# A change to a kernel

A Trainium2 kernel in raw Bass. Each change is traced through the code before it is run; then its result is given, and at the end why.

## The inputs

From the reference program:

~~~python
D_MODEL = 1024
BATCH = 1
SEQ = 512
DEPTH = 2
DEC_BATCH = 8
DEC_SEQ = 1
PAST_LEN = 1024
PAGE_SIZE = 128
N_EVEN = (DEPTH + 1) // 2
N_ODD = DEPTH // 2
POOL_WIDTH = D_MODEL // 2
POOL_GROUPS = 4
POOL_GROUP_DIM = POOL_WIDTH // POOL_GROUPS
POOL_WINDOWS = (2, 4, 8, 16)
POOL_STATE = max(POOL_WINDOWS) - 1
RET_HEADS = 4
RET_QK_DIM = 64
RET_V_DIM = (D_MODEL - POOL_WIDTH) // RET_HEADS
RET_CHUNK = 128
ROPE_BASE = 10000.0
RET_QK = RET_HEADS * RET_QK_DIM
RET_V = RET_HEADS * RET_V_DIM
AB_IN = POOL_WIDTH + 2 * RET_QK + 2 * RET_V
FOX_HEADS = 16
FOX_HEAD_DIM = D_MODEL // FOX_HEADS
FOX_BLOCK = 128
FOX_IN = 3 * D_MODEL + FOX_HEADS
N_MEM = 256
MEM_HEADS = 4
MEM_HEAD_DIM = D_MODEL // MEM_HEADS
N_GROUPS = 4
EXPERTS_PER_GROUP = 4
N_EXPERTS = N_GROUPS * EXPERTS_PER_GROUP
EXPERT_HIDDEN = D_MODEL // 4
TOP_K_FINE = 2
DEEPNORM_ALPHA = (2 * DEPTH) ** 0.25
DEEPNORM_BETA = (8 * DEPTH) ** -0.25
LN_EPS = 1e-5
kernel_name = 'hybrid_pool_retention_fox_hmoe_step'
~~~

The reference program's inputs, by name, type and shape:

~~~text
x_prompt: float32 [1, 512, 1024]
x_sample: float32 [8, 1, 1024]
mem_prompt: float32 [1, 256, 1024]
state_pool: float32 [1, 8, 15, 512]
state_ret: float32 [1, 8, 4, 64, 128]
cache_fox_k: float32 [1, 80, 128, 16, 64]
cache_fox_v: float32 [1, 80, 128, 16, 64]
cache_fox_logf: float32 [1, 80, 128, 16]
cache_mem_k: float32 [2, 8, 256, 4, 256]
cache_mem_v: float32 [2, 8, 256, 4, 256]
page_table: int32 [8, 8]
ln_g: float32 [2, 3, 1024]
ln_b: float32 [2, 3, 1024]
ab_w_in: float32 [1, 1024, 2048]
pool_w: float32 [1, 4, 128, 128]
pool_scale: float32 [1, 512]
ret_gn_g: float32 [1, 512]
ab_w_o: float32 [1, 1024, 1024]
fox_w_in: float32 [1, 1024, 3088]
fox_b_f: float32 [1, 16]
fox_w_o: float32 [1, 1024, 1024]
mem_wq: float32 [2, 1024, 1024]
mem_wkv: float32 [2, 1024, 2048]
mem_wo: float32 [2, 1024, 1024]
moe_w_gc: float32 [2, 1024, 4]
moe_b_gc: float32 [2, 4]
moe_w_gf: float32 [2, 4, 1024, 4]
moe_b_gf: float32 [2, 4, 4]
moe_w_up: float32 [2, 16, 1024, 256]
moe_w_gate: float32 [2, 16, 1024, 256]
moe_w_down: float32 [2, 16, 256, 1024]
~~~

## The kernel

This version passes the check below. Parts that the changes do not touch are left out, as marked.

~~~python
from contextlib import ExitStack
import numpy as np
import concourse.bass as bass
from concourse import mybir
P = 128
D = 1024
KT = D // P
SEQ = 512
NS = 8
T = SEQ + NS
HALF = T // 2
NCH = SEQ // P
# ... lines 13 to 27 left out
PHASES = [("ab_in", 16, "wide"), ("kv0", 16, "mem"), ("ab_o", 8, "halved"), ("mq0", 8, "halved"), ("mo0", 8, "halved"),
          ("kv1", 16, "late"), ("fox_in", 24, "seven"), ("fox_o", 8, "halved"), ("mq1", 8, "halved"), ("mo1", 8, "halved")]
def groups_of(kind, tiles):
    if kind == "late":
        return [(m, 0) for m in range(EARLY, tiles)]
# ... lines 33 to 39 stand in the diff
def evac_engine(name, m, h):
    if name in ("kv0", "kv1") or name == "ab_in" and m >= 12:
# ... lines 42 to 48 stand in the diff
    return name == "kv0" or name == "ab_in" and pos >= 24
BESIDE = [("ab_in", pos) for pos in range(24, 32)] + [("kv0", pos) for pos in range(16)]
class Projections:
    def __init__(self):
        self.start, self.block0, self.seq = {}, {}, []
        nb = 0
        for name, tiles, kind in PHASES:
            self.start[name], self.block0[name] = len(self.seq), nb
            self.seq += [(name, m, h) for m, h in groups_of(kind, tiles)]
            nb += tiles // 2
        self.blocks = nb
        self.bank, self.prev, last = [], [], {}
# ... lines 61 to 67 stand in the diff
            last[b] = g
        first = self.block0["kv1"]
        self.slot = [None if first <= n < first + EARLY // 2 else n % RING for n in range(nb)]
        self.count = []
        n = {"A": 0, "V": 0}
        for name, m, h in self.seq:
            e = evac_engine(name, m, h)
            n[e] += 1
            self.count.append((e, n[e]))
    def groups(self, name):
        s = self.start[name]
        return [(g, m, h) for g, (nm, m, h) in enumerate(self.seq) if nm == name]
# ... lines 80 to 98 left out
        self.start, self.count = {}, []
# ... lines 100 to 108 left out
ROUTER = {"router_acc": ("parts0", "parts1", "logits", "ranks", "rows"),
          "router_out": ("coarse", "fine", "masks", "gate", "onehots0", "onehots1", "rows", "scales", "overflow"),
          "router_act": ("parts0", "parts1", "coarse", "fine", "gates")}
def ln_parts(q, part=1):
    return q + 1 + q // 4 + (part if q % 4 == 3 else 0) if q >= 0 else 0
PROJ = Projections()
# ... lines 115 to 117 left out
    def put(name, a):
        a = np.asarray(a, np.float32)
        full = np.zeros((P, a.shape[1]), np.float32)
        full[:a.shape[0]] = a
        at[name] = (sum(x.shape[1] for x in c), a.shape[1])
        c.append(full)
# ... lines 124 to 136 left out
    pos = np.concatenate([np.arange(SEQ), np.full(NS, 1024)]).astype(f)
# ... lines 138 to 181 left out
def build(nc, a, o):
# ... lines 183 to 190 left out
    with ctx:
# ... lines 192 to 194 left out
        def S(name):
            if name not in sems:
                sems[name] = ctx.enter_context(nc.semaphore(name))
            return sems[name]
        W = sb("W", [P, 8, 2048])
        X = sb("X", [P, KT, T])
        BIG = sb("BIG", [P, 2 * KT * T])
        O = sb("O", [P, KT, T])
        TMP = sb("TMP", [P, KT, T])
        TOK = sb("TOK", [P, NT * D])
        MKV = sb("MKV", [P, 4 * D])
        CS = sb("CS", [P, CONST.shape[1]])
        PRM = sb("PRM", [P, 104])
        EX = sb("EX", [P, 1040])
# ... lines 209 to 217 left out
        def bank(i, n=1):
            return PS[:, i * 512:(i + n) * 512]
# ... lines 220 to 222 left out
        def view(t, start, *dims):
            n = int(np.prod(dims))
            flat = t[:, start:start + n]
            if len(dims) == 1:
                return flat
            names = "abcd"[:len(dims)]
            return flat.rearrange(f"p ({' '.join(names)}) -> p {' '.join(names)}", **dict(zip(names[1:], dims[1:])))
        def bc(ap, axis, n):
            return ap.unsqueeze(axis).to_broadcast(list(ap.shape[:axis]) + [n] + list(ap.shape[axis:]))
        TMPF = TMP[:, :, :].rearrange("p a b -> p (a b)")
        OF = O[:, :, :].rearrange("p a b -> p (a b)")
        HT_ = view(BIG, 0, 16, T)
# ... lines 235 to 237 left out
        U = view(TMPF, 0, 4, 536)
        ROPE_T = view(TMPF, 2144, 2, HALF)
        QDEC = view(TMPF, 2664, 2, SEQ)
        W1 = view(MKV, 0, 4, 536)
        W2 = view(MKV, 2144, 3, 536)
# ... lines 243 to 305 left out
        def page(quad, j):
            slot = (4, 6, 0)[quad] + j // 2
# ... lines 308 to 310 left out
        Wl = [W[:, s, :].rearrange("p (k n) -> p k n", k=KT) for s in range(6)]
# ... lines 312 to 315 left out
        def routed(l, name, step):
            steps = ROUTER[name]
            return S(name), len(steps) * l + steps.index(step) + 1
        def wait_evac(eng, count):
            e, n = count
            eng.wait_ge(S("proj_A" if e == "A" else "proj_V"), n)
        def wait_out(eng, name, half=None, tiles=range(24)):
            av, vv = PROJ.out(name, half, tiles)
            if av:
                eng.wait_ge(S("proj_A"), av)
            if vv:
                eng.wait_ge(S("proj_V"), vv)
        def wait_tr(eng, name, i=None):
            n = dict((x[0], x[1]) for x in TRANSPOSES)[name]
            last = {}
            for j in range(n if i is None else i + 1):
                e, c = TR.out(name, j)
# ... lines 333 to 347 stand in the diff
        KV_IN = view(BIG, 4096, KT, NMEM)
        KV_W = [view(BIG, at, KT, BW) for at in (0, 2048, 6144)]
        KV_BANK = (3, 0, 1, 3, 0, 1)
        KV_OUT = [view(MKV, NMEM * g, NMEM) for g in range(4)] + [EX[:, NMEM * g:NMEM * (g + 1)] for g in range(2)]
# ... lines 352 to 357 left out
        def arrived(n):
            s_ = PROJ.slot[n]
            c = sum(1 for k in range(n + 1) if PROJ.slot[k] == s_)
            return S(f"w_in{s_}"), 16 * c
# ... lines 362 to 383 left out
        def _(sp):
            def load(n):
                name = [p[0] for p in PHASES if PROJ.block0[p[0]] <= n][-1]
                prev = PROJ.before(n)
                if prev is not None:
                    if n >= FIRST1 and prev < FIRST1:
                        sp.wait_ge(*gu_done(0, FIXED - 2))
                    else:
                        sp.wait_ge(S("proj_acc"), PROJ.released(prev))
                s_, _ = arrived(n)
                sp.dma_start(W[:, PROJ.slot[n], :], w_src[name][n - PROJ.block0[name]]).then_inc(s_, 16)
# ... lines 395 to 404 left out
            def value_quad(i):
                if i >= 3:
                    sp.wait_ge(S("pv"), i - 2)
                elif i == 2:
                    sp.wait_ge(S("proj_acc"), max(PROJ.released(n) for n in range(FOX_IN, FOX_IN + 12) if PROJ.slot[n] < 2))
# ... lines 410 to 415 left out
            def memory_values(l, s_):
                for j in range(4):
                    dst = sample(j).rearrange("p (c n) -> p c n", c=2)
                    sp.dma_start(dst, a["cache_mem_v"][l, 4 * s_ + j].rearrange("(c p) n -> p c n", p=P)).then_inc(S("samples"), 16)
            def fixed_gu(l, r):
                for part in range(4):
                    if r == 0:
                        sp.wait_ge(S("proj_acc"), PROJ.released(PROJ.block0[f"mo{l}"] + part))
                    sp.dma_start(GU_FIXED[r % 2][part], a["moe_w_gu"][l, part // 2, 2 * r + part % 2]).then_inc(S(f"fixed_gu{r % 2}"), 16)
            def fixed_dn(l, r):
                for part in range(2):
                    sp.dma_start(DN_FIXED[part], a["moe_w_down"][l, 2 * r + part]).then_inc(S("fixed_dn"), 16)
            for l in range(2):
                if l == 0:
                    half = KT // 2 * BW
                    sp.dma_start(X[:, 0:4, 0:HALF], a["x"][:, 0, 0:4]).then_inc(S("ld_first"), 16)
                    sp.dma_start(W[:, 0, 0:half], w_src["ab_in"][0][:, 0:half]).then_inc(S("ld_first"), 16)
                    sp.dma_start(X[:, 4:8, 0:HALF], a["x"][:, 0, 4:8]).then_inc(S("ld_x0"), 16)
                    sp.dma_start(W[:, 0, half:2 * half], w_src["ab_in"][0][:, half:2 * half]).then_inc(S("w_in0"), 16)
                    sp.dma_start(X[:, :, HALF:T], a["x"][:, 1]).then_inc(S("ld_x1"), 16)
# ... lines 436 to 507 left out
            for dst, src in ((LNG, a["ln_g"]), (LNB, a["ln_b"])):
                sp.dma_start(dst, src[1, 2:3, :].to_broadcast([P, D])).then_inc(S("ld_ln"), 16)
# ... lines 510 to 515 left out
        def _(pe):
            def mm(out, lhsT, rhs, start=True, stop=True, **kw):
                return nc.tensor.matmul(out, lhsT, rhs, start=start, stop=stop, **kw)
            def group(name, pos, src, n=HALF):
                g, m, h = PROJ.groups(name)[pos]
                if g:
                    pe.wait_ge(*arrived(PROJ.block0[name] + m // 2))
                else:
                    pe.wait_ge(S("ld_first"), 32)
                if PROJ.prev[g] is not None:
                    wait_evac(pe, PROJ.count[PROJ.prev[g]])
                w = Wl[PROJ.slot[PROJ.block0[name] + m // 2]]
                b = bank(PROJ.bank[g])
                for k in range(KT):
                    if g == 0 and k == KT // 2:
                        pe.wait_ge(S("ld_x0"), 16)
# ... lines 532 to 537 left out
                last.then_inc(S("proj_acc"), 1)
            def proj(name, src, ready, hooks={}, n=HALF, until=None):
                for pos, (g, m, h) in list(enumerate(PROJ.groups(name)))[:until]:
                    ready(m, h, pos)
# ... lines 542 to 550 stand in the diff
                        last = mm(out, lhs[:, k, :], rhs[:, k, :], start and k == 0, k == 3, skip_group_check=True)
                    return last
# ... lines 553 to 577 stand in the diff
            done = [0]
            def beside(n):
                for name, pos in BESIDE[done[0]:done[0] + n]:
                    if name == "ab_in":
# ... lines 582 to 632 left out
            def windows():
# ... lines 634 to 638 left out
            def rotate(r):
                wait_out(pe, "ab_in", r % 2, [4 + r // 2])
                if r >= 2:
                    pe.wait_ge(S("rope_used"), r - 1)
                mm(bank(6 + r % 2)[:, 0:HALF], cst("rot"), HT_[:, r // 2, (r % 2) * HALF:(r % 2 + 1) * HALF]).then_inc(S("rope_acc"), 1)
            def mix_pool(g):
                pe.wait_ge(S("pool_diff"), 1)
                for u in (2 * g, 2 * g + 1):
                    if u >= 2:
                        pe.wait_ge(S("pool_out"), u - 1)
                    mm(bank(4 + u % 2)[:, 0:HALF], POOLW[:, u // 2, :], DIFF[:, u // 2, (u % 2) * HALF:(u % 2 + 1) * HALF]).then_inc(S("pool_acc"), 1)
            def key_rows(c):
                if c == 0:
                    pe.wait_ge(S("pool_out"), 8)
                    pe.wait_ge(S("rope_out"), 8)
                transposes("ab_k", c, [(f * P, HT_[:, 2 + f, c * P:(c + 1) * P]) for f in range(2)])
            def value_rows(c):
                transposes("ab_v", c, [(f * P, HT_[:, 4 + f, c * P:(c + 1) * P]) for f in range(4)])
            def both(*steps):
# ... lines 658 to 668 stand in the diff
            value_rows(1)
            beside(1)
# ... lines 671 to 673 left out
            transposes("ab_s", 0, [(f * P, HT_[:, 2 + f, SEQ:T]) for f in range(2)])
            transposes("ab_s", 1, [(f * P, HT_[:, 4 + f, SEQ:T]) for f in range(4)])
# ... lines 676 to 738 left out
            for l in range(2):
                if l == 1:
                    proj("kv1", MEMT[1], lambda m, h, pos: pe.wait_ge(S("ld_mem"), 48 + 8 * EARLY) if pos == 0 else None,
# ... lines 742 to 768 left out
                    def new_logits():
                        wait_out(pe, "fox_in", None, range(16))
                        pe.wait_ge(S("qk_out"), 1)
                        for s_ in range(2):
                            for f in range(KT):
                                for j in range(4):
                                    b = 4 * s_ + j
                                    mm(bank(4)[32 * j:32 * j + 16, s_:s_ + 1], QBLK[:, b, f * 16:(f + 1) * 16], HT_[:, 8 + f, SEQ + b:SEQ + b + 1],
                                       f == 0, f == KT - 1)
                        for j in range(4):
                            last = mm(bank(4)[32 * j:32 * j + 16, 2:4], ident16[:, 0:16], FZ[:, SEQ + j:T:4])
# ... lines 780 to 787 stand in the diff
                    to_rows("fv", TMP, range(NCH))
                    for g in range(2):
                        transposes("fvs", g, [(f * P, TMP[:, 4 * g + f, SEQ:T]) for f in range(4)])
# ... lines 791 to 845 left out
                    hooks = {2: lambda: (flip_pages(0), flip_pages(1)), 4: lambda: (flip_pages(2), flip_pages(3)),
# ... lines 847 to 926 left out
                hooks = {1: lambda: sample_keys(0), 9: lambda: sample_keys(1), 13: flip_sample}
# ... lines 928 to 950 left out
                def early_keys(n):
                    if l == 1:
                        return
                    for u in range(halves[0], halves[0] + n):
                        g, part = divmod(u, 2)
# ... lines 956 to 1053 left out
        def _(dve):
            V = nc.vector
            steps = [0]
            def link(ins):
                steps[0] += 1
                ins.then_inc(S("dve_step"), 1)
                dve.wait_ge(S("dve_step"), steps[0])
            def evac(name, put, hooks={}, until=None):
                for pos, (g, m, h) in list(enumerate(PROJ.groups(name)))[:until]:
                    if evac_engine(name, m, h) == "V":
                        dve.wait_ge(S("proj_acc"), g + 1)
# ... lines 1065 to 1070 stand in the diff
            def ln_cent(q, h, name):
                x = X[:, :, h * HALF:(h + 1) * HALF]
                wait_out(dve, name, h)
# ... lines 1074 to 1077 left out
                V.tensor_tensor(x, x, bc(bank(6)[:, 0:HALF], 1, KT), ALU.subtract).then_inc(S("ln_cent"), 1)
# ... lines 1079 to 1085 left out
            def ln_last_cent(q):
                dve.wait_ge(S("ln_mean"), q + 1)
                for a in range(2):
                    x = X[:, 4 * a:4 * a + 4, HALF:T]
                    V.tensor_tensor(x, x, bc(bank(6)[:, 0:HALF], 1, 4), ALU.subtract).then_inc(S("ln_cent"), 1)
# ... lines 1091 to 1109 left out
            def ln_sum_squares(q, h):
                dve.wait_ge(S("ln_sq"), ln_parts(q))
                V.tensor_reduce(XSUM, TMP[:, :, h * HALF:(h + 1) * HALF].rearrange("p k n -> p n k"), AX.X, ALU.add).then_inc(S("ln_sum"), 1)
# ... lines 1113 to 1132 left out
            def spread_queries():
                wait_out(dve, "fox_in", None, range(8))
# ... lines 1135 to 1143 left out
            def forget_log():
                dve.wait_ge(S("f_ln"), 2)
                V.scalar_tensor_tensor(FZ, FZ, 0.0, FA, ALU.min, ALU.subtract).then_inc(S("logf"), 1)
# ... lines 1147 to 1159 left out
            def past_logits(n):
                s_, g = divmod(n, 2)
                dve.wait_ge(S("qk"), 4 * (n + 1))
                V.scalar_tensor_tensor(LGX[:, s_, g * 512:(g + 1) * 512], bank(4 + n), 0.125, CUM[:, s_, g * 512:(g + 1) * 512],
                                       ALU.mult, ALU.subtract).then_inc(S("qk_out"), 1)
# ... lines 1165 to 1168 left out
            def past_max():
# ... lines 1170 to 1175 left out
                V.tensor_tensor(DN, LNEW, MX, ALU.subtract).then_inc(S("s_max"), 1)
# ... lines 1177 to 1194 left out
            def spread_queries_m(l):
                wait_out(dve, f"mq{l}")
                V.tensor_copy(QM[:, :, 0:32:9], HT_[:, 0:8:2, SEQ:T].rearrange("p f b -> p b f"))
                V.tensor_copy(QM[:, :, 4:32:9], HT_[:, 1:8:2, SEQ:T].rearrange("p f b -> p b f")).then_inc(S("qm"), 1)
# ... lines 1199 to 1211 left out
                put_sample(bank(6), s_)
            V.memset(bank(0, 8), 0.0).then_inc(S("ps_zero"), 1)
# ... lines 1214 to 1222 stand in the diff
                dve.wait_ge(S("ld_const"), 16)
                V.tensor_copy(IDENT_B, ident)
# ... lines 1225 to 1247 stand in the diff
                dve.wait_ge(S("rope_acc"), r + 1)
                wait_out(dve, "ab_in", r % 2, [4 + r // 2])
                V.tensor_tensor(ROPE_T[:, r % 2, :], bank(6 + r % 2)[:, 0:HALF], cst("sin")[:, hc], ALU.mult).then_inc(S("rope_used"), 1)
                link(V.tensor_tensor(x, x, cst("cos")[:, hc], ALU.mult))
                dve.wait_ge(S("rope_used"), r + 1)
                V.tensor_tensor(x, x, ROPE_T[:, r % 2, :], ALU.add).then_inc(S("rope_out"), 1)
            def key_rows(c):
# ... lines 1255 to 1260 stand in the diff
                    V.tensor_tensor(QDEC[:, q, :].rearrange("p (c i) -> p c i", c=NCH), HT_[:, q, 0:SEQ].rearrange("p (c i) -> p c i", c=NCH),
                                           bc(cst("qdec")[:, q * P:(q + 1) * P], 1, NCH), ALU.mult)
                for odd in range(2):
# ... lines 1264 to 1272 stand in the diff
                dve.wait_ge(S("ret_sc"), c + 1)
                for odd in range(2):
# ... lines 1275 to 1295 left out
            for u in range(9):
                if u < 8:
                    x = RO[:, u // 2, (u % 2) * HALF:(u % 2 + 1) * HALF]
                    dve.wait_ge(S("hn_mean"), u + 1)
                    V.tensor_tensor(x, x, bank(4 + u % 2)[:, 0:HALF], ALU.subtract).then_inc(S("hn_cent"), 1)
                if u >= 1:
# ... lines 1302 to 1307 left out
                    V.scalar_tensor_tensor(x, x, PRM[:, 100 + v // 2:101 + v // 2], HT_[:, 8 + v // 2, (v % 2) * HALF:(v % 2 + 1) * HALF],
                                           ALU.mult, ALU.mult).then_inc(S("hn_out"), 1)
            evac("ab_o", residual, ln_hooks(0, "ab_o", 0, 8, 10, 12))
# ... lines 1311 to 1376 stand in the diff
                    for v in range(34):
                        if v < 32:
# ... lines 1379 to 1446 left out
                V.tensor_tensor(CE, C4, bc(CM, 2, 4), ALU.subtract).then_inc(S("router_out"), 1)
# ... lines 1448 to 1454 left out
                V.tensor_tensor(F2, F2, F1, ALU.subtract).then_inc(S("router_out"), 1)
# ... lines 1456 to 1504 left out
                for c in range(2):
                    part = slice(c * NT, (c + 1) * NT)
# ... lines 1507 to 1579 left out
                def row(n, k):
                    t = ORDER[n]
                    w = P if t < NCH else NS
                    return SM[0:w, 720 + 4 * t + k:721 + 4 * t + k]
                def add_second(n):
# ... lines 1585 to 1589 left out
                    V.tensor_scalar(row(n, 1), row(n, 0), -1.0 / D, None, ALU.mult).then_inc(S("z_mv"), 1)
# ... lines 1591 to 1593 left out
                def scale_rows(n):
# ... lines 1595 to 1600 left out
                    V.scalar_tensor_tensor(z, z, row(n, 2), LNB[0:w, :], ALU.mult, ALU.add).then_inc(S("z_rows"), 1)
# ... lines 1602 to 1609 left out
        def _(act):
            A = nc.scalar
            def copy(out, in_, scale=None):
                if scale is None:
                    return A.activation(out, in_, ACT.Copy)
                return A.activation(out, in_, ACT.Copy, scale=scale)
            def put_out(name, pos, put):
                g, m, h = PROJ.groups(name)[pos]
                if evac_engine(name, m, h) == "A":
                    act.wait_ge(S("proj_acc"), g + 1)
                    put(m, h, bank(PROJ.bank[g])).then_inc(S("proj_A"), 1)
            def evac(name, put, hooks={}, until=None):
                for pos in range(len(PROJ.groups(name)))[:until]:
                    put_out(name, pos, put)
                    if pos in hooks:
                        hooks[pos]()
# ... lines 1626 to 1636 left out
            def ln_square(q, h):
                act.wait_ge(S("ln_cent"), ln_parts(q))
                A.activation(TMP[:, :, h * HALF:(h + 1) * HALF], X[:, :, h * HALF:(h + 1) * HALF], ACT.Square).then_inc(S("ln_sq"), 1)
            def ln_last_square(q):
                for a in range(2):
                    act.wait_ge(S("ln_cent"), ln_parts(q, a))
                    A.activation(TMP[:, 4 * a:4 * a + 4, HALF:T], X[:, 4 * a:4 * a + 4, HALF:T], ACT.Square).then_inc(S("ln_sq"), 1)
            def ln_last_finish(q, between):
                act.wait_ge(S("ln_var"), q + 1)
                act.wait_ge(S("ln_norm"), ln_parts(q - 1))
                A.activation(SD, bank(7)[:, 0:HALF], ACT.Sqrt, bias=cst("eps")).then_inc(S("ln_sd"), 1)
                between()
                p0 = (q // 4 * 3 + 1) * KT
                for k in range(5):
                    act.wait_ge(S("ln_norm"), ln_parts(q, k // 4))
                    x = X[:, k, HALF:T]
                    A.activation(x, x, ACT.Identity, scale=PRM[:, p0 + k:p0 + k + 1], bias=PRM[:, 48 + p0 + k:49 + p0 + k]).then_inc(S("ln_out"), 1)
            def ln_finish(q, h, between=None):
# ... lines 1655 to 1657 left out
                A.activation(SD, bank(7)[:, 0:HALF], ACT.Sqrt, bias=cst("eps")).then_inc(S("ln_sd"), 1)
# ... lines 1659 to 1661 left out
                p0 = ((q // 4) * 3 + (q % 4) // 2) * KT
                for k in range(KT):
                    x = X[:, k, h * HALF:(h + 1) * HALF]
# ... lines 1665 to 1670 stand in the diff
            totals = {}
            act.wait_ge(S("ld_x1"), 16)
            act.dma_start(PRM[:, :], a["prm"]).then_inc(S("ld_prm"), 16)
            act.dma_start(STATE_POOL, a["state_pool"][0].rearrange("b t c -> (b t) c")).then_inc(S("ld_pool"), 16)
            act.dma_start(W[:, 7, 0:512], a["pool_w"]).then_inc(S("ld_pool"), 16)
# ... lines 1676 to 1683 left out
            def put_abin(m, h, src):
# ... lines 1685 to 1687 left out
            def load_memory():
                act.dma_start(MEMT[0], a["mem"]).then_inc(S("ld_mem"), 16)
            def store_pool():
                wait_out(act, "ab_in", None, range(4))
                store(o["pool_new"], U[:, :, 16 + SEQ - 15:16 + T], "st_early")
            def mix_pool(g):
                act.wait_ge(S("ld_prm"), 64)
                for u in (2 * g, 2 * g + 1):
                    act.wait_ge(S("pool_acc"), u + 1)
                    A.activation(O[:, u // 2, (u % 2) * HALF:(u % 2 + 1) * HALF], bank(4 + u % 2)[:, 0:HALF], ACT.Copy,
# ... lines 1698 to 1705 stand in the diff
            beside(1)
            value_rows(2)
            value_rows(3)
            beside(1)
            tr("ab_s", 0, lambda src: copy(KVS[0:NS, 0:256], src[0:NS, 0:256], 0.125))
            tr("ab_s", 1, lambda src: copy(KVS[0:NS, 256:768], src[0:NS, :]))
            for c in range(NCH):
                beside(1)
                act.wait_ge(S("ret_o"), c + 1)
                for odd in range(2):
                    copy(RO[:, odd::2, c * P:(c + 1) * P], bank(7 - 4 * odd)[:, 0:256].rearrange("p (h i) -> p h i", h=2)).then_inc(S("ret_o_out"), 1)
# ... lines 1717 to 1723 left out
            for odd in range(2):
                copy(RO[:, odd::2, SEQ:T], bank(3)[:, 0:4 * NS].rearrange("p (h b o) -> p h b o", h=2, o=2)[:, :, :, odd]).then_inc(S("rs_o_out"), 1)
            beside(2)
            for u in range(8):
# ... lines 1728 to 1732 left out
                A.activation(HN[:, u % 2, 0, :], RO[:, u // 2, (u % 2) * HALF:(u % 2 + 1) * HALF], ACT.Square).then_inc(S("hn_sq"), 1)
                beside(1)
                act.wait_ge(S("hn_var"), u + 1)
                A.activation(HN[:, u % 2, 1, :], bank(6 + u % 2)[:, 0:HALF], ACT.Sqrt, bias=cst("eps")).then_inc(S("hn_sd"), 1)
# ... lines 1737 to 1739 left out
            for l in range(2):
                qi = 4 * l
                if l == 1:
                    def forget():
                        act.wait_ge(S("ld_prm"), 64)
                        for h in range(2):
                            act.wait_ge(S("f_acc"), h + 1)
                            A.activation(FZ[:, h * HALF:(h + 1) * HALF], bank(6 + h)[0:16, 0:HALF], ACT.Identity, bias=BF).then_inc(S("fz"), 1)
                    def forget_exp():
                        act.wait_ge(S("f_abs"), 1)
                        A.activation(FA, FA, ACT.Exp, scale=-1.0).then_inc(S("f_ln"), 1)
                        act.wait_ge(S("f_ln"), 1)
                        A.activation(FA, FA, ACT.Ln, bias=cst("one")[0:16, :]).then_inc(S("f_ln"), 1)
                    def forget_rows():
                        act.wait_ge(S("logf_rows"), 1)
                        copy(LROW[:, 0:NCH, :], bank(6)[:, 0:64].rearrange("p (t h) -> p t h", t=NCH))
                        copy(LROW[0:NS, NCH, :], bank(6)[0:NS, 64:80]).then_inc(S("logf_out"), 1)
                        act.wait_ge(S("logf_out"), 1)
                        store(o["logf"][0:SEQ].rearrange("(t p) h -> p t h", p=P), LROW[:, 0:NCH, :], "st_logf")
                        store(o["logf"][SEQ:T], LROW[0:NS, NCH, :], "st_logf")
                    def put_fox(m, h, src):
# ... lines 1761 to 1772 stand in the diff
                        if b == 2:
                            forget_rows()
                    act.wait_ge(S("c_parts"), 1)
                    act.dma_start(C3[32:48, :], C_MID).then_inc(S("ld_c3"), 16)
                    act.dma_start(C3[64:80, :], C_LOW).then_inc(S("ld_c3"), 16)
                    wait_out(act, "fox_in")
                    store(o["fox_k"], HT_[:, 8:16, :], "st_fk")
# ... lines 1780 to 1788 left out
                    def past_exp(s_):
                        act.wait_ge(S("s_max"), 2)
                        A.activation(LGX[:, s_, :], LGX[:, s_, :], ACT.Exp, bias=SQ[:, 3, s_:s_ + 1], accum_out=SQ[:, 5, s_:s_ + 1]).then_inc(S("s_weights"), 1)
                    def new_exp():
                        act.wait_ge(S("s_max"), 2)
                        A.activation(SQ[:, 6, :], SQ[:, 4, :], ACT.Exp).then_inc(S("s_weights"), 1)
                    def put_flipped(g):
                        act.wait_ge(S("st_fvs"), 16)
                        act.wait_ge(S("s_turn"), g + 2)
                        copy(PTX[:, g // 2, (g % 2) * 4:(g % 2) * 4 + 4, :], bank(2 + g % 2).rearrange("p (c r) -> p c r", c=4)).then_inc(S("s_turned"), 1)
# ... lines 1799 to 1841 left out
                def put_flipped_m():
                    act.wait_ge(S("s_turn"), 5 * l + 1)
                    copy(PTM, bank(3).rearrange("p (s c r) -> p s c r", s=2, c=2)).then_inc(S("s_turned"), 1)
                for u in range(19):
# ... lines 1846 to 1851 left out
                    if u >= 3:
# ... lines 1853 to 1857 left out
                        copy(MPT[:, h % 2, :, qt * P:(qt + 1) * P], bank(4 + v % 2)[:, 0:256].rearrange("p (k i) -> p k i", k=2)).then_inc(S("ma_te"), 1)
# ... lines 1859 to 2006 left out
        def _(pool):
# ... lines 2008 to 2028 left out
                def link(ins):
                    gate_steps[0] += 1
                    ins.then_inc(S("gate_step"), 1)
                    pool.wait_ge(S("gate_step"), gate_steps[0])
# ... lines 2033 to 2163 left out
~~~

## The check

Each version is built for the chip and then run in the instruction-level simulator with its race detector on. The run must end, and the outputs must be finite and agree with the reference within bounds. A version can fail by a data race, a semaphore race, a deadlock, NaN or inf, wrong values, a read of memory that it has not written, or a refusal by the build. The simulator fills memory that was never written with NaN and refuses most reads of bytes that still belong to an earlier tile. The race detector takes semaphore waits and drains, with what follows from them, as order. Queue order serves between TensorE's matmuls and transposes, except in the row-tile case below; on another engine it does not order a compute instruction's write after an earlier compute instruction's read, whatever the distance. It also counts as data races, when nothing orders them, two engines on one PSUM bank and 32-partition quadrant, reads included; two matmuls from different row tiles of one tiling mode into one bank and quadrant; and two Pool instructions in which different Q7 cores both read or both write the same 16 partitions, the cores being counted from each operand's start partition. A wait on an engine's compute instruction covers its earlier compute instructions. Most reads of SBUF or PSUM bytes last written under another tensor's name are refused, padding included.

## Change 1, to the kernel above

~~~diff
--- before.py
+++ after.py
@@ -33,7 +33,8 @@
     if kind == "seven":
         return [(0, 0), (0, 1), (1, 0), (1, 1)] + [(2 * b + m, h) for b in range(1, tiles // 2) for m, h in ((0, 0), (1, 1), (1, 0), (0, 1))]
     if kind == "wide":
-        return [(m, h) for m in range(tiles) for h in range(2)]
+        ends = [[(m, h) for m in tile for h in range(2)] for tile in (range(2), range(12, tiles))]
+        return ends[0] + [(2 * b + m, h) for b in range(1, 6) for m, h in ((0, 0), (1, 1), (1, 0), (0, 1))] + ends[1]
     if kind == "halved":
         return [(m, h) for h in range(2) for m in range(tiles)]
     return [(m, 0) for m in range(tiles)]
@@ -42,7 +43,7 @@
         return "A"
     if name in ("ab_o", "mo0", "mo1", "fox_o"):
         return "V"
-    if name == "fox_in" and m >= 2:
+    if name in ("ab_in", "fox_in") and m >= 2:
         return "A" if (m % 2, h) == (0, 0) else "V"
     return "A" if (m + h) % 2 == 0 else "V"
 def beside_retention(name, pos):
@@ -61,7 +62,7 @@
         for g, (name, m, h) in enumerate(self.seq):
             pos = g - self.start[name]
             b = pos % 2 if beside_retention(name, pos) else pos % 4
-            if name == "fox_in" and pos >= 4:
+            if name == "fox_in" and pos >= 4 or name == "ab_in" and 4 <= pos < 24:
                 b = (3 * (pos // 4 % 2), 2, 1, 2)[pos % 4]
             self.bank.append(b)
             self.prev.append(last.get(b))
@@ -333,15 +334,21 @@
                 last[e] = c
             for e, c in last.items():
                 eng.wait_ge(S("tr_" + e), c)
-        XT_ = view(TOK, 0, 3, 4, HALF)
-        TX1, TX2, TX3, TX4 = XT_[:, 0], XT_[:, 1], XT_[:, 2], view(MKV, 0, 4, HALF)
-        S1, S2, S3, S4 = [view(MKV, 4 * HALF + 512 * j, 4, P) for j in range(4)]
-        P1S, U2S, U3S = [view(MKV, 4 * HALF + 2048 + HALF * j, HALF) for j in range(3)]
+        def x_sums(start, fourth):
+            x = view(TOK, start, 3, 4, HALF)
+            return x[:, 0], x[:, 1], x[:, 2], fourth
+        X_SUMS = {"ab_in": x_sums(1024, view(W[:, 7, 512:2048], 0, 4, HALF)), "fox_in": x_sums(0, view(MKV, 0, 4, HALF))}
+        W_SUMS = {"ab_in": [view(W[:, 5, :], 512 * j, 4, P) for j in range(4)],
+                  "fox_in": [view(MKV, 4 * HALF + 512 * j, 4, P) for j in range(4)]}
+        PARTIAL = {"ab_in": [view(EX, HALF * j, HALF) for j in range(3)],
+                   "fox_in": [view(MKV, 4 * HALF + 2048 + HALF * j, HALF) for j in range(3)]}
         X11, X12 = X[:, 0:4, 0:HALF], X[:, 0:4, HALF:T]
         X21, X22 = X[:, 4:8, 0:HALF], X[:, 4:8, HALF:T]
-        SEVEN = range(1, 12)
-        def quarters(b):
-            w = Wl[PROJ.slot[PROJ.block0["fox_in"] + b]]
+        SEVEN = {"ab_in": range(1, 6), "fox_in": range(1, 12)}
+        def nth(name, b):
+            return b + (len(SEVEN["ab_in"]) if name == "fox_in" else 0)
+        def quarters(name, b):
+            w = Wl[PROJ.slot[PROJ.block0[name] + b]]
             return w[:, 0:4, 0:P], w[:, 4:8, 0:P], w[:, 0:4, P:2 * P], w[:, 4:8, P:2 * P]
         block = ctx.enter_context(nc.Block())
         FIRST1 = PROJ.block0["kv1"] + EARLY // 2
@@ -542,9 +549,12 @@
                     group(name, pos, src, n)
                     if pos in hooks:
                         hooks[pos]()
-            def seven(b, hooks):
-                g0 = PROJ.start["fox_in"] + 4 * b
-                a11, a12, a21, a22 = quarters(b)
+            def seven(name, b, hooks):
+                g0 = PROJ.start[name] + 4 * b
+                TX1, TX2, TX3, TX4 = X_SUMS[name]
+                S1, S2, S3, S4 = W_SUMS[name]
+                o = nth(name, b)
+                a11, a12, a21, a22 = quarters(name, b)
                 c0, c2, c1, _ = [bank(PROJ.bank[g0 + j])[:, 0:HALF] for j in range(4)]
                 def product(out, lhs, rhs, start):
                     for k in range(4):
@@ -553,25 +563,25 @@
                 def after(pos):
                     if pos in hooks:
                         hooks[pos]()
-                pe.wait_ge(*arrived(PROJ.block0["fox_in"] + b))
+                pe.wait_ge(*arrived(PROJ.block0[name] + b))
                 wait_evac(pe, PROJ.count[PROJ.prev[g0]])
                 product(c0, a11, X11, True).then_inc(S("seven_acc"), 1)
-                pe.wait_ge(S("seven_s"), 4 * b - 2)
+                pe.wait_ge(S("seven_s"), 4 * o - 2)
                 wait_evac(pe, PROJ.count[PROJ.prev[g0 + 2]])
                 product(c1, S2, TX2, True).then_inc(S("seven_acc"), 1)
-                pe.wait_ge(S("seven_A"), b)
+                pe.wait_ge(S("seven_A"), o)
                 product(c0, a12, X21, False).then_inc(S("proj_acc"), 1)
                 after(4 * b)
-                pe.wait_ge(S("seven_s"), 4 * b - 1)
-                pe.wait_ge(S("seven_V"), 2 * b - 1)
+                pe.wait_ge(S("seven_s"), 4 * o - 1)
+                pe.wait_ge(S("seven_V"), 2 * o - 1)
                 product(c1, S3, TX3, False).then_inc(S("seven_acc"), 1)
                 wait_evac(pe, PROJ.count[PROJ.prev[g0 + 1]])
                 product(c2, S1, TX1, True).then_inc(S("proj_acc"), 1)
                 after(4 * b + 1)
-                pe.wait_ge(S("seven_V"), 2 * b)
+                pe.wait_ge(S("seven_V"), 2 * o)
                 product(c1, a22, TX4, False).then_inc(S("proj_acc"), 1)
                 after(4 * b + 2)
-                pe.wait_ge(S("seven_s"), 4 * b)
+                pe.wait_ge(S("seven_s"), 4 * o)
                 wait_evac(pe, PROJ.count[g0 + 1])
                 product(c2, S4, X22, False).then_inc(S("proj_acc"), 1)
                 after(4 * b + 3)
@@ -658,11 +668,13 @@
                 for f in steps:
                     f()
             pe.wait_ge(S("ps_zero"), 1)
-            proj("ab_in", X, lambda m, h, pos: pe.wait_ge(S("ld_x1"), 16) if pos == 1 else None,
-                 {7: windows, 10: lambda: rotate(0), 11: lambda: rotate(1), 12: lambda: rotate(2), 13: lambda: both(lambda: rotate(3), lambda: mix_pool(0)),
-                  14: lambda: both(lambda: rotate(4), lambda: mix_pool(1)), 15: lambda: both(lambda: rotate(5), lambda: mix_pool(2)),
-                  16: lambda: both(lambda: mix_pool(3)), 17: lambda: rotate(6), 18: lambda: rotate(7),
-                  20: lambda: key_rows(0), 21: lambda: key_rows(1), 22: lambda: key_rows(2), 23: lambda: key_rows(3)}, until=24)
+            hooks = {7: windows, 11: lambda: rotate(0), 13: lambda: rotate(1), 14: lambda: rotate(2),
+                     15: lambda: both(lambda: rotate(3), lambda: mix_pool(0)), 16: lambda: both(lambda: rotate(4), lambda: mix_pool(1)),
+                     17: lambda: both(lambda: rotate(5), lambda: mix_pool(2)), 18: lambda: both(lambda: rotate(6), lambda: mix_pool(3)),
+                     19: lambda: rotate(7), 21: lambda: key_rows(0), 22: lambda: key_rows(1), 23: lambda: both(lambda: key_rows(2), lambda: key_rows(3))}
+            proj("ab_in", X, lambda m, h, pos: pe.wait_ge(S("ld_x1"), 16) if pos == 1 else None, hooks, until=4)
+            for b in SEVEN["ab_in"]:
+                seven("ab_in", b, hooks)
             beside(1)
             wait_out(pe, "ab_in", None, range(12))
             value_rows(0)
@@ -780,8 +792,8 @@
                         last.then_inc(S("new_acc"), 1)
                     hooks = {1: forget, 8: logf_rows, 36: new_logits, **{17 + 2 * i: lambda i=i: key_quad(i) for i in range(16)}}
                     proj("fox_in", X, lambda m, h, pos: None, hooks, until=4)
-                    for b in SEVEN:
-                        seven(b, hooks)
+                    for b in SEVEN["fox_in"]:
+                        seven("fox_in", b, hooks)
                     wait_out(pe, "fox_in")
                     pe.wait_ge(S("new_out"), 1)
                     pe.wait_ge(S("qk_out"), 2)
@@ -1065,6 +1077,56 @@
                         put(m, h, bank(PROJ.bank[g])).then_inc(S("proj_V"), 1)
                     if pos in hooks:
                         hooks[pos]()
+            def x_sums(name):
+                TX1, TX2, TX3, _ = X_SUMS[name]
+                link(V.tensor_tensor(TX1, X12, X11, ALU.subtract))
+                link(V.tensor_tensor(TX2, X22, TX1, ALU.subtract))
+                link(V.tensor_tensor(TX3, X22, X12, ALU.subtract))
+            def fourth_sum(name):
+                link(V.tensor_tensor(X_SUMS[name][3], X21, X_SUMS[name][1], ALU.subtract))
+            def weight_sum(name, b, j):
+                a11, a12, a21, a22 = quarters(name, b)
+                S1, S2, S3, S4 = W_SUMS[name]
+                if j == 0:
+                    dve.wait_ge(*arrived(PROJ.block0[name] + b))
+                elif j != 2:
+                    dve.wait_ge(S("seven_s"), 4 * nth(name, b) - (3 if j == 1 else 2))
+                out, x, y, op = ((S1, a21, a22, ALU.add), (S2, S1, a11, ALU.subtract),
+                                 (S3, a11, a21, ALU.subtract), (S4, a12, S2, ALU.subtract))[j]
+                V.tensor_tensor(out, x, y, op).then_inc(S("seven_s"), 1)
+            def seven(name, b, row, hooks):
+                g0 = PROJ.start[name] + 4 * b
+                o = nth(name, b)
+                P1S, U2S, U3S = PARTIAL[name]
+                c0, c2, c1, _ = [bank(PROJ.bank[g0 + j])[:, 0:HALF] for j in range(4)]
+                def put(j, src, part):
+                    g, m, h = PROJ.groups(name)[4 * b + j]
+                    dve.wait_ge(S("proj_acc"), g + 1)
+                    V.tensor_tensor(row(m, h), src, part, ALU.add).then_inc(S("proj_V"), 1)
+                def after(pos):
+                    if pos in hooks:
+                        hooks[pos]()
+                dve.wait_ge(S("seven_acc"), 3 * o - 1)
+                dve.wait_ge(S("seven_A"), o)
+                if b > 1:
+                    wait_evac(dve, PROJ.count[g0 - 1])
+                V.tensor_tensor(U2S, c1, P1S, ALU.add).then_inc(S("seven_V"), 1)
+                after(4 * b)
+                dve.wait_ge(S("seven_acc"), 3 * o)
+                V.tensor_tensor(U3S, c1, P1S, ALU.add).then_inc(S("seven_V"), 1)
+                dve.wait_ge(S("seven_V"), 2 * o)
+                put(1, c2, U3S)
+                after(4 * b + 1)
+                if b + 1 in SEVEN[name]:
+                    dve.wait_ge(S("seven_s"), 4 * o)
+                    for j in range(3):
+                        weight_sum(name, b + 1, j)
+                put(2, c1, P1S)
+                after(4 * b + 2)
+                put(3, c2, U2S)
+                if b + 1 in SEVEN[name]:
+                    weight_sum(name, b + 1, 3)
+                after(4 * b + 3)
             def residual(m, h, src):
                 x = X[:, m, h * HALF:(h + 1) * HALF]
                 return V.scalar_tensor_tensor(x, x, ALPHA, src[:, 0:HALF], ALU.mult, ALU.add)
@@ -1214,9 +1276,10 @@
             V.memset(QPAIR, 0.0)
             link(V.memset(QM, 0.0))
             V.memset(U[:, :, 0:16], 0.0).then_inc(S("u_pad"), 1)
+            def abin_row(m, h):
+                return U[:, m, 16 + h * HALF:16 + (h + 1) * HALF] if m < 4 else HT_[:, m - 4, h * HALF:(h + 1) * HALF]
             def put_abin(m, h, src):
-                dst = U[:, m, 16 + h * HALF:16 + (h + 1) * HALF] if m < 4 else HT_[:, m - 4, h * HALF:(h + 1) * HALF]
-                return V.tensor_copy(dst, src[:, 0:HALF])
+                return V.tensor_copy(abin_row(m, h), src[:, 0:HALF])
             e_ = 16 + SEQ
             sums = [W1[:, 0], W2[:, 0], W1[:, 2], W2[:, 2]]
             def tables():
@@ -1225,23 +1288,27 @@
                 V.tensor_copy(CAUSAL_B, cst("causal"))
                 V.tensor_copy(SEL_B, cst("stack3", 96))
                 V.memset(C3, 0.0)
-            def window_sums():
-                wait_out(dve, "ab_in", None, range(4))
-                dve.wait_ge(S("u_pad"), 1)
-                link(V.tensor_tensor(W1[:, :, 1:e_], U[:, :, 1:e_], U[:, :, 0:e_ - 1], ALU.add))
-                link(V.tensor_tensor(W2[:, :, 3:e_], W1[:, 1:4, 3:e_], W1[:, 1:4, 1:e_ - 2], ALU.add))
-                link(V.tensor_tensor(W1[:, 2:4, 7:e_], W2[:, 1:3, 7:e_], W2[:, 1:3, 3:e_ - 4], ALU.add))
-                link(V.tensor_tensor(W2[:, 2, 15:e_], W1[:, 3, 15:e_], W1[:, 3, 7:e_ - 8], ALU.add))
-            def differences():
+            def window_sum(step):
+                if step == 0:
+                    wait_out(dve, "ab_in", None, range(4))
+                    dve.wait_ge(S("u_pad"), 1)
+                    link(V.tensor_tensor(W1[:, :, 1:e_], U[:, :, 1:e_], U[:, :, 0:e_ - 1], ALU.add))
+                elif step == 1:
+                    link(V.tensor_tensor(W2[:, :, 3:e_], W1[:, 1:4, 3:e_], W1[:, 1:4, 1:e_ - 2], ALU.add))
+                else:
+                    link(V.tensor_tensor(W1[:, 2:4, 7:e_], W2[:, 1:3, 7:e_], W2[:, 1:3, 3:e_ - 4], ALU.add))
+                    link(V.tensor_tensor(W2[:, 2, 15:e_], W1[:, 3, 15:e_], W1[:, 3, 7:e_ - 8], ALU.add))
+            def differences(groups):
                 dve.wait_ge(S("win_acc"), 1)
-                for g in range(4):
+                for g in groups:
                     w = 2 ** (g + 1)
                     V.scalar_tensor_tensor(DIFF[:, g, 16:SEQ], sums[g][:, 32:e_], 1.0 / w, U[:, g, 32:e_], ALU.mult, ALU.subtract)
                     link(V.tensor_tensor(DIFF[:, g, 0:16], sums[g][:, 16:32], cst("rcount")[:, 16 * g:16 * g + 16], ALU.mult))
                     V.tensor_tensor(DIFF[:, g, 0:16], DIFF[:, g, 0:16], U[:, g, 16:32], ALU.subtract)
                     link(V.tensor_tensor(DIFF[:, g, SEQ:T], bank(4)[:, g * NS:(g + 1) * NS], U[:, g, e_:16 + T], ALU.add))
                     last = V.scalar_tensor_tensor(DIFF[:, g, SEQ:T], DIFF[:, g, SEQ:T], 1.0 / w, U[:, g, e_:16 + T], ALU.mult, ALU.subtract)
-                last.then_inc(S("pool_diff"), 1)
+                if g == 3:
+                    last.then_inc(S("pool_diff"), 1)
             def rotate(r):
                 hc = slice((r % 2) * HALF, (r % 2 + 1) * HALF)
                 x = HT_[:, r // 2, hc]
@@ -1255,6 +1322,9 @@
                 g = TR.start["ab_k"] + c
                 dve.wait_ge(S("tr_acc"), g + 1)
                 V.tensor_tensor(K_TOK[:, c, :], bank(4 + g % 2)[:, 0:256], cst("kdec"), ALU.mult).then_inc(S("tr_V"), 1)
+            def both(*steps):
+                for f in steps:
+                    f()
             def decayed_queries():
                 dve.wait_ge(S("rope_out"), 8)
                 for q in range(2):
@@ -1264,9 +1334,22 @@
                     rows = slice(64 * odd, 64 * odd + 64)
                     last = V.tensor_copy(QPAIR[rows, :, :, odd], HT_[rows, 0:2, SEQ:T])
                 last.then_inc(S("ret_qdec"), 1)
-            evac("ab_in", put_abin, {5: tables, 8: window_sums, 9: differences, 11: lambda: rotate(0), 12: lambda: rotate(1), 13: lambda: rotate(2),
-                                     14: lambda: rotate(3), 15: lambda: rotate(4), 16: lambda: rotate(5), 18: lambda: rotate(6), 19: lambda: rotate(7),
-                                     20: decayed_queries, 21: lambda: key_rows(0), 22: lambda: key_rows(1), 23: lambda: key_rows(2), 24: lambda: key_rows(3)})
+            dve.wait_ge(S("ld_first"), 32)
+            dve.wait_ge(S("ld_x0"), 16)
+            dve.wait_ge(S("ld_x1"), 16)
+            x_sums("ab_in")
+            evac("ab_in", put_abin, until=3)
+            fourth_sum("ab_in")
+            for j in range(4):
+                weight_sum("ab_in", 1, j)
+            g0 = PROJ.start["ab_in"]
+            assert [evac_engine(*PROJ.seq[g0 + n]) for n in range(4)] == ["A", "V", "V", "A"]
+            hooks = {5: tables, 8: lambda: window_sum(0), 9: lambda: window_sum(1), 10: lambda: window_sum(2), 12: lambda: both(lambda: differences((0, 1)), lambda: rotate(0)),
+                     13: lambda: differences((2, 3)), 14: lambda: rotate(1), 15: lambda: rotate(2), 16: lambda: rotate(3), 17: lambda: rotate(4),
+                     18: lambda: rotate(5), 19: lambda: rotate(6), 20: lambda: rotate(7), 21: decayed_queries, 22: lambda: key_rows(0),
+                     23: lambda: both(lambda: key_rows(1), lambda: key_rows(2), lambda: key_rows(3))}
+            for b in SEVEN["ab_in"]:
+                seven("ab_in", b, abin_row, hooks)
             wait_tr(dve, "ab_s")
             V.tensor_tensor(KDIAG[0:NS], bc(KVS[0:NS, 0:256], 1, NS), bc(ident[0:NS, 0:NS], 2, 256), ALU.mult).then_inc(S("kdiag"), 1)
             for c in range(NCH):
@@ -1311,66 +1394,24 @@
             for l in range(2):
                 qi = 4 * l
                 if l == 1:
+                    def fox_row(m, h):
+                        return HT_[:, m, h * HALF:(h + 1) * HALF] if m < 16 else TMP[:, m - 16, h * HALF:(h + 1) * HALF]
                     def put_fox(m, h, src):
-                        dst = HT_[:, m, h * HALF:(h + 1) * HALF] if m < 16 else TMP[:, m - 16, h * HALF:(h + 1) * HALF]
-                        return V.tensor_copy(dst, src[:, 0:HALF])
+                        return V.tensor_copy(fox_row(m, h), src[:, 0:HALF])
                     wait_tr(dve, "z")
-                    link(V.tensor_tensor(TX1, X12, X11, ALU.subtract))
-                    link(V.tensor_tensor(TX2, X22, TX1, ALU.subtract))
-                    link(V.tensor_tensor(TX3, X22, X12, ALU.subtract))
-                    def weight_sum(b, j):
-                        a11, a12, a21, a22 = quarters(b)
-                        if j == 0:
-                            dve.wait_ge(*arrived(PROJ.block0["fox_in"] + b))
-                        elif j != 2:
-                            dve.wait_ge(S("seven_s"), 4 * b - (3 if j == 1 else 2))
-                        out, x, y, op = ((S1, a21, a22, ALU.add), (S2, S1, a11, ALU.subtract),
-                                         (S3, a11, a21, ALU.subtract), (S4, a12, S2, ALU.subtract))[j]
-                        V.tensor_tensor(out, x, y, op).then_inc(S("seven_s"), 1)
+                    x_sums("fox_in")
                     def fourth():
                         dve.wait_ge(S("st_mkv"), 48)
-                        link(V.tensor_tensor(TX4, X21, TX2, ALU.subtract))
+                        fourth_sum("fox_in")
                         for j in range(4):
-                            weight_sum(1, j)
-                    def seven(b, hooks):
-                        g0 = PROJ.start["fox_in"] + 4 * b
-                        c0, c2, c1, _ = [bank(PROJ.bank[g0 + j])[:, 0:HALF] for j in range(4)]
-                        def put(j, src, part):
-                            g, m, h = PROJ.groups("fox_in")[4 * b + j]
-                            dve.wait_ge(S("proj_acc"), g + 1)
-                            dst = HT_[:, m, h * HALF:(h + 1) * HALF] if m < 16 else TMP[:, m - 16, h * HALF:(h + 1) * HALF]
-                            V.tensor_tensor(dst, src, part, ALU.add).then_inc(S("proj_V"), 1)
-                        def after(pos):
-                            if pos in hooks:
-                                hooks[pos]()
-                        dve.wait_ge(S("seven_acc"), 3 * b - 1)
-                        dve.wait_ge(S("seven_A"), b)
-                        if b > 1:
-                            wait_evac(dve, PROJ.count[g0 - 1])
-                        V.tensor_tensor(U2S, c1, P1S, ALU.add).then_inc(S("seven_V"), 1)
-                        after(4 * b)
-                        dve.wait_ge(S("seven_acc"), 3 * b)
-                        V.tensor_tensor(U3S, c1, P1S, ALU.add).then_inc(S("seven_V"), 1)
-                        dve.wait_ge(S("seven_V"), 2 * b)
-                        put(1, c2, U3S)
-                        after(4 * b + 1)
-                        if b + 1 in SEVEN:
-                            dve.wait_ge(S("seven_s"), 4 * b)
-                            for j in range(3):
-                                weight_sum(b + 1, j)
-                        put(2, c1, P1S)
-                        after(4 * b + 2)
-                        put(3, c2, U2S)
-                        if b + 1 in SEVEN:
-                            weight_sum(b + 1, 3)
-                        after(4 * b + 3)
+                            weight_sum("fox_in", 1, j)
                     hooks = {3: forget_abs, 6: forget_log, 8: forget_sums, 12: clear_queries, 16: spread_queries,
                              26: lambda: past_sums(0), 27: lambda: past_sums(1), 29: lambda: past_logits(0), 33: lambda: past_logits(1),
                              38: new_logits, 41: lambda: past_logits(2), 47: lambda: past_logits(3)}
                     evac("fox_in", put_fox, hooks, until=4)
                     fourth()
-                    for b in SEVEN:
-                        seven(b, hooks)
+                    for b in SEVEN["fox_in"]:
+                        seven("fox_in", b, fox_row, hooks)
                     past_max()
                     sample_steps = {3: past_norm, 14: lambda: new_values(0), 16: lambda: pick(0), 17: lambda: out_fox(0),
                                     26: lambda: new_values(1), 28: lambda: pick(1), 29: lambda: out_fox(1)}
@@ -1665,6 +1706,12 @@
                     A.activation(x, x, ACT.Identity, scale=PRM[:, p0 + k:p0 + k + 1], bias=PRM[:, 48 + p0 + k:49 + p0 + k]).then_inc(S("ln_out"), 1)
             def ln_hooks(q, h, p0, p1):
                 return {p0: lambda: ln_square(q, h), p1: lambda: ln_finish(q, h)}
+            def partial(name, b):
+                g0 = PROJ.start[name] + 4 * b
+                act.wait_ge(S("seven_acc"), 3 * nth(name, b) - 2)
+                if b > 1:
+                    wait_evac(act, PROJ.count[g0 - 2])
+                copy(PARTIAL[name][0], bank(PROJ.bank[g0])[:, 0:HALF]).then_inc(S("seven_A"), 1)
             def store(dst, src, name="stored"):
                 act.dma_start(dst, src).then_inc(S(name), 16)
                 totals[name] = totals.get(name, 0) + 16
@@ -1698,8 +1745,14 @@
                                  scale=PRM[:, 96 + u // 2:97 + u // 2]).then_inc(S("pool_out"), 1)
             def value_rows(c):
                 tr("ab_v", c, lambda src: copy(V_TOK[:, c, :], src))
-            evac("ab_in", put_abin, {5: load_memory, 9: store_pool, 13: lambda: mix_pool(0), 14: lambda: mix_pool(1), 15: lambda: mix_pool(2),
-                                     16: lambda: mix_pool(3)}, until=24)
+            hooks = {5: load_memory, 9: store_pool, 15: lambda: mix_pool(0), 16: lambda: mix_pool(1), 17: lambda: mix_pool(2), 18: lambda: mix_pool(3)}
+            evac("ab_in", put_abin, until=4)
+            for b in SEVEN["ab_in"]:
+                partial("ab_in", b)
+                for pos in range(4 * b, 4 * b + 4):
+                    put_out("ab_in", pos, put_abin)
+                    if pos in hooks:
+                        hooks[pos]()
             beside(1)
             value_rows(0)
             value_rows(1)
@@ -1761,12 +1814,8 @@
                         return copy(HT_[:, m, h * HALF:(h + 1) * HALF] if m < 16 else TMP[:, m - 16, h * HALF:(h + 1) * HALF], src[:, 0:HALF])
                     evac("fox_in", put_fox, {1: forget}, until=4)
                     act.wait_ge(S("st_mkv"), 48)
-                    for b in SEVEN:
-                        g0 = PROJ.start["fox_in"] + 4 * b
-                        act.wait_ge(S("seven_acc"), 3 * b - 2)
-                        if b > 1:
-                            wait_evac(act, PROJ.count[g0 - 2])
-                        copy(P1S, bank(PROJ.bank[g0])[:, 0:HALF]).then_inc(S("seven_A"), 1)
+                    for b in SEVEN["fox_in"]:
+                        partial("fox_in", b)
                         if b == 1:
                             forget_exp()
                         put_out("fox_in", 4 * b, put_fox)
~~~

### Trace

1. The hunks, in order.
- `groups_of("wide")`: positions 4..23 become blocks b=1..5 in the order (0,0),(1,1),(1,0),(0,1); the ends keep their order.
- `evac_engine`: for `ab_in` tiles 2..11, A takes (even, 0) and V takes the rest.
- Banks: positions 4..23 use (3 or 0),2,1,2.
- Operand tables: X sums in TOK 1024:4144, fourth sum in `W[:,7,512:1552]`, weight sums in `W[:,5,0:2048]`, partials in EX 0:780. `nth` numbers the blocks across both phases.
- PE: `seven(name, b, hooks)`, and moved hooks.
- DVE: sums and `seven` generalised, with `window_sum`, `differences` and `both` split or added.
- ACT: `partial`, used in both phases.

2. Groups and banks. Positions 0..3 use banks 0,1,2,3, with engines A,V,V,A (the assert matches). Block 1 uses 3,2,1,2; block 2 uses 0,2,1,2; block 5 uses 3,2,1,2. Block 1's `prev` values are position 3 for bank 3, position 2 for bank 2 and position 1 for bank 1, so none is None in `wait_evac`. Position 24 takes bank 0 (prev 16) and 25 takes bank 1 (prev 22). Bank 3 is later used by retention, but PE first executes `wait_out(pe, "ab_in", None, range(12))`, covering positions 0..23.

3. Semaphore numbers. `ab_in` has o=1..5 and `fox_in` has o=b+5=6..16. At o=1, `seven_s` reaches 4 and PE asks for 2 before S2, 3 before S3 and S1, and 4 before S4. `seven_acc` gives 1,2,3: ACT waits 1, DVE waits 2 and 3. `seven_V` gives 1,2. For fox b=1: `seven_s` 22,23,24, `seven_acc` 16,17,18, `seven_V` 11,12. These equal five blocks' totals (20, 15, 10) plus the first block's values. Each semaphore has one incrementing engine, so the counts continue in order.

4. Does PE meet a reader on a bank? ACT reads c0 after `seven_acc` 3o-2; PE writes c0 again only after `seven_A` o. DVE reads c1 into U2S, and PE writes c1 again after `seven_V` 2o-1; DVE reads it into U3S, and PE continues after 2o. DVE's `put(1, c2, U3S)` is followed by PE's `wait_evac(pe, PROJ.count[g0 + 1])` before the last c2 product. The next block's first c2 write waits for g0-1. PSUM is kept apart.

5. Could weight sums be rewritten early? For b+1, S1..S3 are written after `put(1)`, which waited for the S1 product; PE order puts the S2 and S3 products before it. S4 is written after `put(3)`, which waited for the S4 product. S4's formula reads S2, and DVE waits for `seven_s` 4o before rewriting S2. P1S's rewrite waits for g0-2 (its last reader), U2S's for g0-1. All reuse closes.

6. First reads of X and TX. DVE waits `ld_first` 32, `ld_x0` 16 and `ld_x1` 16, so both halves of X have landed. The three sums are linked; `fourth_sum` is linked before `weight_sum(...,1,0)`. PE's wait for 2 on `seven_s` follows all four. `evac(..., until=3)` drains positions 1 and 2 first; position 3 belongs to ACT. PE's block 1 therefore gets its bank clearances.

7. Weight slots. DVE waits `arrived` at block b+1. If block 4 shares slot 0, its load needs block 0 released, four groups; DVE asks for it during block 3. The value of `RING` is left out. `value_quad` waits for projection slots only at i==2, when it loads slots 0 and 1, while quads 0 and 1 take slots 4..7. That fits a ring of four with slot 5 outside it, although `Wl` has six entries; the printed lines do not settle this fully.

8. Early hooks. `windows` follows position 7. DVE `window_sum(0)` at 8 needs tiles 0..3, all positions 0..7. Steps 1 and 2 at 9 and 10 keep the links. `differences((0,1))` at 12 needs `win_acc`, already issued by PE; (2,3) at 13 raises `pool_diff` on g==3, after all earlier DVE work. `mix_pool(0)` runs on PE at 15. No cycle.

9. Rotations. PE `rotate(0)` at 11 needs tile 4 half 0, position 8; DVE runs it at 12. PE `rotate(1)` at 13 needs position 11, drained by DVE before block 3; DVE runs it at 14. PE `rotate(2)` at 14 needs position 10 and `rope_used` 1. PE `rotate(3)` at 15 needs `rope_used` 2, from DVE 14. PE `rotate(4)` at 16 needs 3, from DVE 15. PE `rotate(5)` at 17 needs 4, from DVE 16, which stands before U3S and waits only for `rope_acc` 4. PE `rotate(6)` at 18 needs 5, from DVE 17. PE `rotate(7)` at 19 needs 6, from DVE 18. DVE 19 and 20 finish. Each wait points backwards.

10. Is ROPE_T overwritten while read? `rotate(r+2)` writes the half that r's add reads. Between them `rotate(r+1)` links a later DVE instruction, whose wait covers that add. Closed.

11. Pool products. PE `mix_pool(1)` at 16 needs `pool_out` 1 and 2, from ACT at 15. ACT there waits for `pool_acc` 2, issued by PE at 15, and then does `partial` for block 4, which PE needs before position 16's end. `mix_pool(2)` and `(3)` repeat this at 17 and 18. ACT does not wait on a PE step blocked by it.

12. Keys. PE `key_rows(0)` at 21 needs `pool_out` 8 (ACT 18) and `rope_out` 8 (DVE 20). DVE reads it at 22. PE issues rows 2 and 3 at 23: row 2 needs row 0 drained, done at DVE 22; row 3 needs row 1 drained, the first of DVE's three at 23. DVE reaches 23 after position 23's `proj_acc`, which precedes PE's hook. Banks 4 and 5 were cleared by `pool_out` 8.

13. Storage lifetimes. The last TOK operand, TX1, is read by position 21's product, before the first key transpose, so K_TOK cannot race with it wherever it lies. V_TOK comes later still. W1 and W2 lie in MKV 0:3752, and the new operands avoid MKV. TX4 starts at 512, beyond `pool_w` in 0:512, and 1040 elements fit in 1536. The places of DIFF, QPAIR, STATE_POOL and MEMT[0], and any early load into slot 5, are left out; no printed line puts one there.

14. Legality. The new sums have both inputs in SBUF from partition 0, so no quadrant mismatch arises. DVE's `row` outputs take one PSUM and one SBUF input; the Trainium skill's PSUM page allows at most one tensor input from PSUM. The local `o` in `seven` hides the outputs only inside that function. DVE's formerly final hook at 24 moved to 23, and positions 24..31 are all A.

15. Weighing. No cycle, bank conflict or miscounted wait was found. The riskiest new access is the reuse of `W[:,5,:]` for S1..S4: within the phase, `put(1)` and `put(3)` waiting on `proj_acc` close it. What remains is overlap with storage whose lines are left out. The forecast is a pass, with a race or wrong values from such an alias as the residue.

Verdict before the run: it passes the check (chance of passing: 75 in 100).

### Result

The version passed the check. It also gave the right result on a Trainium2 chip.

## Why change 1 passed

A near version deadlocked:

~~~text
DeadlockException: Deadlock detected!
simulate(): machine quiescent with 33 timeline(s) still parked — deadlock:
  core 0 I-10865: parked on SemWait { wait: SyncWait { sync_type: semaphore, id: 111, ant_name: Some("pool_acc"), wait_mode: sem_ge_imm, wait_value: Some(1), wait_reg: None }, receive_overhead_ns: 8 }
  core 0 I-12365: parked on SemWait { wait: SyncWait { sync_type: semaphore, id: 194, ant_name: Some("router_out"), wait_mode: sem_ge_imm, wait_value: Some(4), wait_reg: None }, receive_overhead_ns: 35 }
[cut]
~~~

From that version to this one:

~~~diff
--- before.py
+++ after.py
@@ -669,8 +669,8 @@
                     f()
             pe.wait_ge(S("ps_zero"), 1)
-            hooks = {7: windows, 11: lambda: rotate(0), 13: lambda: both(lambda: rotate(1), lambda: rotate(2)), 14: lambda: rotate(3),
-                     15: lambda: both(lambda: rotate(4), lambda: mix_pool(0)), 16: lambda: mix_pool(1),
-                     17: lambda: both(lambda: rotate(5), lambda: rotate(6), lambda: mix_pool(2)), 18: lambda: both(lambda: rotate(7), lambda: mix_pool(3)),
-                     20: lambda: key_rows(0), 21: lambda: key_rows(1), 22: lambda: key_rows(2), 23: lambda: key_rows(3)}
+            hooks = {7: windows, 11: lambda: rotate(0), 13: lambda: rotate(1), 14: lambda: rotate(2),
+                     15: lambda: both(lambda: rotate(3), lambda: mix_pool(0)), 16: lambda: both(lambda: rotate(4), lambda: mix_pool(1)),
+                     17: lambda: both(lambda: rotate(5), lambda: mix_pool(2)), 18: lambda: both(lambda: rotate(6), lambda: mix_pool(3)),
+                     19: lambda: rotate(7), 21: lambda: key_rows(0), 22: lambda: key_rows(1), 23: lambda: both(lambda: key_rows(2), lambda: key_rows(3))}
             proj("ab_in", X, lambda m, h, pos: pe.wait_ge(S("ld_x1"), 16) if pos == 1 else None, hooks, until=4)
             for b in SEVEN["ab_in"]:
@@ -1345,8 +1345,8 @@
             g0 = PROJ.start["ab_in"]
             assert [evac_engine(*PROJ.seq[g0 + n]) for n in range(4)] == ["A", "V", "V", "A"]
-            hooks = {5: tables, 8: lambda: window_sum(0), 9: lambda: window_sum(1), 10: lambda: window_sum(2), 12: lambda: differences((0, 1)),
-                     13: lambda: differences((2, 3)), 14: lambda: both(lambda: rotate(0), lambda: rotate(1)), 15: lambda: both(lambda: rotate(2), lambda: rotate(3)),
-                     16: lambda: rotate(4), 18: lambda: both(lambda: rotate(5), lambda: rotate(6)), 19: lambda: rotate(7),
-                     20: decayed_queries, 21: lambda: key_rows(0), 22: lambda: key_rows(1), 23: lambda: both(lambda: key_rows(2), lambda: key_rows(3))}
+            hooks = {5: tables, 8: lambda: window_sum(0), 9: lambda: window_sum(1), 10: lambda: window_sum(2), 12: lambda: both(lambda: differences((0, 1)), lambda: rotate(0)),
+                     13: lambda: differences((2, 3)), 14: lambda: rotate(1), 15: lambda: rotate(2), 16: lambda: rotate(3), 17: lambda: rotate(4),
+                     18: lambda: rotate(5), 19: lambda: rotate(6), 20: lambda: rotate(7), 21: decayed_queries, 22: lambda: key_rows(0),
+                     23: lambda: both(lambda: key_rows(1), lambda: key_rows(2), lambda: key_rows(3))}
             for b in SEVEN["ab_in"]:
                 seven("ab_in", b, abin_row, hooks)
~~~

The easiest place to break was the interleaving of the rotation hooks on PE and DVE. By the code, PE's `rotate(r)` for r >= 2 waits for `rope_used` >= r-1, which DVE raises in its own `rotate`. In `seven`, DVE's hook 14 comes after `put(2, c1, P1S)`, which waits for `proj_acc` of position 14. PE issues that product only after its hook 13.

The near version ran PE `rotate(2)` at 13, waiting for `rope_used` 1, but DVE `rotate(0)` at 14. Each waited for the other. The message shows a wait for `pool_acc` 1, likely ACT's `mix_pool(0)`, since PE never reached its hook 15. The printed part does not name the rope pair, so the cycle comes from the code.

Here `12: lambda: both(lambda: differences((0, 1)), lambda: rotate(0))` raises `rope_used` to 1 before PE's `14: lambda: rotate(2)`. PE rotations 3 to 7, at 15 to 19, need 2 to 6, which DVE supplies at 14 to 18. DVE's hook 16 stands before `U3S` and needs only `seven_acc` 11 and work already issued. In each case the supplier can run before PE's wait. The simulator and the chip run both passed.

The trace in hindsight. The forecast was right. Step 9 decided it: it paired every PE rotation with the DVE hook that raises `rope_used`, and the recount agrees. One phrase there is false: "waits only for `rope_acc` 4". DVE `rotate(3)` also has `wait_out` for tile 5, half 1 (position 9), met earlier, and a linked step, which waits only for DVE's own instruction, so the conclusion stands. Step 7 guessed at `RING` and slot 5, and step 13 left the places of DIFF, QPAIR, STATE_POOL and MEMT[0] open. Steps 8 and 12 relied on the unprinted bodies of `windows` and `transposes`. The pass settles these doubts for the simulated run: no alias or early load was caught there.

To carry over. When hooks are moved between engines that share a reordered product sequence, place each hook against the exact product and `proj_acc` wait around it, and check that every semaphore supplier is reachable before the waiting engine's next product.
